# A change to a kernel

A Trainium2 kernel in raw Bass. Each change is traced through the code before it is run; then its result is given, and at the end why.

## The inputs

From the reference program:

~~~python
D_MODEL = 1024
BATCH = 1
SEQ = 512
DEPTH = 2
HEAD_DIM = 64
ROPE_THETA = 10000.0
NORM_EPS = 1e-6
BLOCK = 128
A_HEADS = 6
IDX_HEADS = 8
IDX_DIM = 64
TOPK_MAX = 256
B_GROUPS = ((128, 1), (512, 4), (2048, 16))
B_HEADS_PER_GROUP = 4
B_HEADS = B_HEADS_PER_GROUP * len(B_GROUPS)
C_HEADS = 8
C_KV_HEADS = 2
C_WINDOW = 128
N_BRANCHES = 3
D_FF = 4 * D_MODEL
IN_WIDTHS = (A_HEADS * HEAD_DIM, HEAD_DIM, HEAD_DIM,
             IDX_HEADS * IDX_DIM, IDX_DIM, IDX_HEADS,
             B_HEADS * HEAD_DIM, B_HEADS * HEAD_DIM, B_HEADS * HEAD_DIM,
             C_HEADS * HEAD_DIM, C_KV_HEADS * HEAD_DIM, C_KV_HEADS * HEAD_DIM,
             N_BRANCHES * D_MODEL)
IN_WIDTH = sum(IN_WIDTHS)
CTX_LEN = 256
GRID_W = 64
FOURIER_WIDTH = D_MODEL // 4
N_FOURIER_HEADS = 4
FOURIER_HEAD_DIM = FOURIER_WIDTH // N_FOURIER_HEADS
V_HEAD_DIM = 64
QK_NOPE_DIM = 64
QK_ROPE_DIM = 32
QK_HEAD_DIM = QK_NOPE_DIM + QK_ROPE_DIM
MLA_WIDTH = N_MLA_HEADS * V_HEAD_DIM
N_MOD = 6
def setup_inputs(seed=0):
    out = dict(first_inputs(seed))
    for name, value in second_inputs(seed + 1).items():
        if name != "x":
            out[name + "_2"] = value
    return out
def setup_inputs(seed=0):
    import zlib
    import numpy as np
    out = dict(_drawn_inputs(seed))
    spreads = {}
    factors = {'idx_k_norm': 3.43,
     'sinks': 8.0,
     'ctx_2': 3.958,
     'g_mix_2': 8.0,
     'b_fourier_2': 8.0,
     'g_q_a_2': 8.0,
     'g_kv_a_2': 8.0,
     'g_ffn_2': 6.681,
     'b_dw_2': 6.765,
     'g_final_2': 2.822}
    for name, (base, spread) in spreads.items():
        noise = np.random.default_rng([zlib.crc32(name.encode()), seed]).standard_normal(out[name].shape)
        drawn = base * np.exp(spread * noise) if base else spread * noise
        out[name] = __import__('jax').numpy.asarray(drawn.astype(out[name].dtype))
    for name, factor in factors.items():
        out[name] = (out[name] * factor).astype(out[name].dtype)
    return out
~~~

## The kernel

This version passes the check below. Parts that the changes do not touch are left out, as marked.

~~~python
from contextlib import ExitStack
import numpy as np
import concourse.bass as bass
from concourse import mybir
P = 128
F32 = mybir.dt.float32
F32R = mybir.dt.float32r
I32 = mybir.dt.int32
ACT = mybir.ActivationFunctionType
ALU = mybir.AluOpType
AX = mybir.AxisListType
D = 1024
KT = D // P
T = 512
QB = T // P
DEPTH = 2
HD = 64
# ... lines 18 to 24 left out
A_HEADS, IDX_HEADS, B_HPG, C_HEADS = 6, 8, 4, 8
# ... lines 26 to 70 left out
def turn_ring():
    at, n = {}, 0
    for u in range(N_UNITS + 1):
# ... lines 74 to 77 left out
        if (ADA_AT.get(u - 1, 0) + 1) % GATHER == 0:
# ... lines 79 to 118 left out
    half = HD // 2
# ... lines 120 to 126 left out
TC = 256
TA = T + TC
# ... lines 129 to 142 left out
    for c, (_, pairs, _) in enumerate(FFN_CHUNKS):
# ... lines 144 to 153 left out
def pieces(l, both=None):
    lat, con = (0, T, 0), (1, TC, T)
    return (lat, con) if (l == 0 if both is None else both) else (lat,)
PIECE = 256
PIECES = (("a", 0, PIECE, 0), ("b", 0, PIECE, PIECE), ("c", 1, TC, T))
def thirds(l, both=None):
# ... lines 160 to 177 left out
def span_of(name):
    return {"a": (PIECE, 0), "b": (PIECE, PIECE), "c": (TC, T), "0": (T, 0), "1": (TC, T)}[name[-1]]
# ... lines 180 to 182 left out
SIDES2 = {l: [(qb, 0) for qb in range(QB)] + [(qb, 1) for qb in range(TC // P if l == 0 else 0)] for l in range(DEPTH)}
UNITS2 = {l: [(p, qb, side) for p in range(PAIRS2) for qb, side in SIDES2[l]] for l in range(DEPTH)}
UNIT2 = {0: 0, 1: len(UNITS2[0])}
def blocks2(l, u):
    return 2 * (TA if UNITS2[l][u][2] == 0 else TC) // P
def fourier_banks(l, side, c):
    return (6, 7) if side == c else (4, 5) if l or side else (0, 1)
def projections(l, p):
    first = ("K", "KC", "QA", "QB") if l == p == 0 else ("QA", "K", "QB", "KC")
    return first + (("VA", "VB", "VC") if p % 2 == 0 else ()) + (("QC",) if l == 0 else ())
# ... lines 193 to 198 stand in the diff
    return PLACES.index((n, place_))
def works(engine, l, p):
    if engine == BY_PE:
        return projections(l, p)
    if engine == BY_ACT:
# ... lines 204 to 207 left out
def rotated_by(l, p, odd=None):
    order = [(0, 0, 0), (0, 1, 1), (0, 1, 0), (0, 2, 0), (1, 0, 0), (1, 1, 1), (1, 1, 0), (1, 2, 1), (1, 2, 0)]
    return order.index((l, p, 0 if odd is None else odd)) + 1
def split_keys(l, p, odd=None):
    order = [(0, 0, 1), (0, 1, 0), (0, 2, 0), (1, 0, 1), (1, 1, 1), (1, 1, 0), (1, 2, 1), (1, 2, 0)]
    return max(n + 1 for n, one in enumerate(order) if one[:2] == (l, p) and odd in (None, one[2]))
def values_of(buf, p, name):
    first, last = VALUES[name]
    return buf[:, first:last + 1, (p % 4) * 2 * VH:((p % 4) + 2) * 2 * VH]
# ... lines 217 to 222 left out
def turn_ring_2():
    at, copied, chunk, counts = {}, [], {}, {"ACT": 0, "DVE": 0}
    def place_(key, engine):
        at[key] = len(copied)
        counts[engine] += 1
        copied.append((engine, counts[engine]))
    for l in range(DEPTH):
        for u in range(len(UNITS2[l]) + 1):
            if u < len(UNITS2[l]):
                for c in range(blocks2(l, u) // 4):
                    chunk[l, u, c] = len(chunk)
                    place_(("T", l, u, c), "ACT" if c else "DVE")
    return at, copied, chunk
RING2, COPIED2, CHUNK2 = turn_ring_2()
# ... lines 237 to 243 left out
def shape_constants_2():
# ... lines 245 to 254 left out
    ropes = np.concatenate([table, np.ones((P, TC), np.float32)], axis=1)
    ropes[0:64], ropes[96:P, T:] = 1.0, 0.0
    def dft(n, reps=1):
        a = 2.0 * np.pi * ((np.arange(n)[:, None] * np.arange(n)[None, :]) % n) / n
        return np.cos(a), np.sin(a)
    c64, s64 = dft(64)
# ... lines 261 to 263 left out
    for n in (T, TC):
        c, s_ = dft(n)
        scale = 1.0 / np.sqrt(n * 64.0)
        both = np.stack([c * scale, -s_ * scale], axis=1)
# ... lines 268 to 271 left out
def place(nc, at, name, shape, dt=F32):
    return nc.alloc_sbuf_tensor_at(name, shape, dt, offset=at), (at + 4 * int(np.prod(shape[1:])) + 31) // 32 * 32
# ... lines 274 to 277 left out
def two_stacks(nc, io, out):
    m, s = Names(), Names()
    with ExitStack() as ctx:
        at = 16512
        m.hT, at = place(nc, at, "hT", [P, KT, T])
        m.wst, at = place(nc, at, "wst", [P, 2, SLAB])
        m.whi, at = place(nc, at, "whi", [P, 2, SLAB], F32R)
        m.wlo, at = place(nc, at, "wlo", [P, 2, SLAB], F32R)
        m.xh, at = place(nc, at, "xh", [P, KT, T], F32R)
        m.xl, at = place(nc, at, "xl", [P, KT, T], F32R)
        m.cst, at = place(nc, at, "cst", [P, 258 + 2 * GATHER])
        m.sm1, at = place(nc, at, "sm1", [P, 75])
        m.nsink, m.rden, m.nmax = m.sm1[:, 42:58], m.sm1[:, 58:66], m.sm1[:, 66:70]
        m.mods, at = place(nc, at, "mods", [P, DEPTH, 6 * KT * 2])
        region = at = beside_weights(at)
        m.cosT, at = place(nc, region, "cosT", [P, T])
        m.sinT, at = place(nc, at, "sinT", [P, T])
        m.masks, at = place(nc, at, "masks", [P, MASKS])
        a_area = at = beside_weights(at)
        m.AQ, at = place(nc, at, "AQ", [P, 3, T])
        m.AK, at = place(nc, at, "AK", [P, T])
        iq_area = at
        m.IQ, at = place(nc, at, "IQ", [P, 4, T])
        ik_area = at
        m.IK, at = place(nc, at, "IK", [P, T])
        m.VC, at = place(nc, at, "VC", [P, QB, 2 * HD])
        m.VA, at = place(nc, at, "VA", [P, QB, HD])
        m.IW, at = place(nc, at, "IW", [P, QB, IDX_HEADS])
        cq_area = at
        m.CQ, at = place(nc, at, "CQ", [P, 4, T])
        m.CK, at = place(nc, at, "CK", [P, T])
        ma_area = at
        m.MA, at = place(nc, at, "MA", [P, 1152])
        m.ikraw, _ = place(nc, ma_area, "ikraw", [P, T])
        m.iknorm, _ = place(nc, ma_area + 2048, "iknorm", [P, T])
        m.OC, _ = place(nc, iq_area, "OC", [P, 4, T])
        m.OB, _ = place(nc, ik_area, "OB", [P, 2, T])
        m.OA, _ = place(nc, cq_area, "OA", [P, 3, T])
        m.mh, _ = place(nc, a_area, "mh", [P, KT, T], F32R)
        m.ml, _ = place(nc, a_area + 16384, "ml", [P, KT, T], F32R)
        b_area = at = beside_weights(at)
        assert a_area + 32768 <= b_area
        m.BQK, at = place(nc, at, "BQK", [P, 12, T])
        m.VB, at = place(nc, at, "VB", [P, QB, 12 * HD])
        m.oh, _ = place(nc, b_area, "oh", [P, 9, T], F32R)
        m.ol, _ = place(nc, b_area + 18432, "ol", [P, 9, T], F32R)
        m.uh, _ = place(nc, b_area, "uh", [P, KT, T], F32R)
        m.ul, _ = place(nc, b_area + 16384, "ul", [P, KT, T], F32R)
        work = at
        m.S4, at = place(nc, at, "S4", [P, 4, 4 * P])
        m.PT, at = place(nc, at, "PT", [P, 5, 4 * P])
        m.rows, at = place(nc, at, "rows", [P, 256])
        m.Rs, at = place(nc, at, "Rs", [P, 2, P])
        m.den, at = place(nc, at, "den", [P, 8])
        m.top8, at = place(nc, at, "top8", [P, 3, 8])
        m.cs, at = place(nc, at, "cs", [P, KT, 64])
        m.rstd, at = place(nc, at, "rstd", [P, T])
        m.rtok, at = place(nc, at, "rtok", [P, QB])
        m.warm, at = place(nc, at, "warm", [P, 1])
        assert at <= 229376, at
        m.R, _ = place(nc, work, "R", [P, 2, T])
        m.xs, _ = place(nc, work + 4096, "xs", [P, 2, T])
        m.xc, _ = place(nc, work + 8192, "xc", [P, T])
        m.sg, _ = place(nc, work, "sg", [P, 6, T])
        m.mt, _ = place(nc, work + 12288, "mt", [P, 2, T])
        m.mtmp, _ = place(nc, work + 16384, "mtmp", [P, T])
        m.ur, _ = place(nc, work, "ur", [P, 2, T])
        m.us, _ = place(nc, work + 4096, "us", [P, 2, T])
        m.sq, _ = place(nc, work + 10240, "sq", [P, 2, T])
        m.vT, _ = place(nc, work + 10240, "vT", [P, 2, T])
        m.cosR, _ = place(nc, work + 14336, "cosR", [P, T])
        m.sinR, _ = place(nc, work + 16384, "sinR", [P, T])
        m.gsum, _ = place(nc, work + 14336, "gsum", [P, T])
        m.gsq, _ = place(nc, work + 16384, "gsq", [P, T])
        m.rik, _ = place(nc, work + 18432, "rik", [P, T])
        m.posi, _ = place(nc, work, "posi", [P, P], I32)
        m.ang, _ = place(nc, work + 512, "ang", [P, P])
        m.turns, _ = place(nc, work + 1024, "turns", [P, 2, P])
        m.red, _ = place(nc, work + 2048, "red", [P, 2, P])
        m.tab, _ = place(nc, work + 18432, "tab", [P, 2, P])
        m.cT, at = place(nc, region, "cT", [P, KT, TC])
        m.xch, at = place(nc, at + 64, "xch", [P, KT, TC], F32R)
        v_area = at - 4 * KT * TC
        m.V4, _ = place(nc, v_area, "V4", [P, 6, 2 * HG * VH])
        m.csq, _ = place(nc, at, "csq", [P, KT, TC])
        m.xcl, at = place(nc, at, "xcl", [P, KT, TC], F32R)
        m.sm2, at = place(nc, at, "sm2", [P, SMALL2])
        m.mod, at = place(nc, at, "mod", [P, DEPTH, 6, KT, 2])
        m.G, at = place(nc, at, "G", [P, DEPTH, 2, KT, 2])
        m.gG, at = place(nc, at, "gG", [P, KT])
        m.g2, at = place(nc, at, "g2", [P, KT])
        m.ropes, at = place(nc, at, "ropes", [P, TA])
        base2 = at = beside_weights(at)
        m.fT, at = place(nc, at, "fT", [P, 2, TA])
        assert at <= b_area
        m.crstd, _ = place(nc, base2, "crstd", [P, TC])
        m.cxn, _ = place(nc, base2 + 1024, "cxn", [P, 2, TC])
        o_area = at
        m.OT2, at = place(nc, at, "OT2", [P, PAIRS2, TA])
        m.cqr, _ = place(nc, o_area, "cqr", [P, 3, TA])
        m.ckvr, _ = place(nc, o_area + 9216, "ckvr", [P, TA])
        m.krr, _ = place(nc, o_area + 12288, "krr", [P, 2, TA])
        m.f2h, _ = place(nc, o_area, "f2h", [P, 2, TA], F32R)
        m.f2l, _ = place(nc, o_area + 6144, "f2l", [P, 2, TA], F32R)
        c_area = at
        m.cqh, at = place(nc, at, "cqh", [P, 3, TA], F32R)
        m.cql, at = place(nc, at, "cql", [P, 3, TA], F32R)
        m.ckvh, at = place(nc, at, "ckvh", [P, TA], F32R)
        m.ckvl, at = place(nc, at, "ckvl", [P, TA], F32R)
        m.dft, _ = place(nc, c_area, "dft", [P, 2 * P + QB * 2 * T + 2 * 2 * TC])
        w2_area = at
        m.S2, at = place(nc, at, "S2", [P, 4, TA])
        m.PT2, at = place(nc, at, "PT2", [P, 5, 4 * P])
        m.Rs2, at = place(nc, at, "Rs2", [P, 2, P])
        m.none, at = place(nc, at, "none", [P, 1])
        qs0, at = place(nc, at, "qs0", [P, T])
        ko1_area = at
        ko1, at = place(nc, at, "ko1", [P, TA])
        m.den2, at = place(nc, at, "den2", [P, 8])
# ... lines 397 to 399 left out
        qol1, _ = place(nc, at - 4 * T, "qol1", [P, T], F32R)
        m.roots, at = place(nc, at, "roots", [P, 4, QB])
        m.both, at = place(nc, at, "both", [P, 3, QB])
        m.warm2, at = place(nc, at, "warm2", [P, 1])
        assert at <= 229344, at
# ... lines 405 to 410 stand in the diff
        m.Qh, at = place(nc, x_area, "Qh", [P, 2, TA], F32R)
        m.Ql, at = place(nc, at, "Ql", [P, 2, TA], F32R)
        m.Kh, at = place(nc, at, "Kh", [P, 2, TA], F32R)
        m.Kl, at = place(nc, at, "Kl", [P, 2, TA], F32R)
        m.Qoh, _ = place(nc, at, "Qoh", [P, 2, TA], F32R)
# ... lines 416 to 428 left out
        m.gch, at = place(nc, at + 64, "gch", [P, KT, TC], F32R)
        m.gcl, at = place(nc, at, "gcl", [P, KT, TC], F32R)
# ... lines 431 to 435 left out
        n_area = w2_area + 64
        m.sq2, _ = place(nc, n_area, "sq2", [P, 2, T])
        m.sum2, _ = place(nc, w2_area + 12288, "sum2", [P, TA])
# ... lines 439 to 484 left out
        s.dft_in = sem("dft_in")
# ... lines 486 to 491 left out
        s.t2_done, s.r2_done, s.r2_copied = sem("t2_done"), sem("r2_done"), sem("r2_copied")
        s.t2_dve, s.t2_act, s.pv2_done = sem("t2_dve"), sem("t2_act"), sem("pv2_done")
        s.rden2_ready, s.o2_ready = sem("rden2_ready"), sem("o2_ready")
        s.oth_ready, s.mixed = sem("oth_ready"), sem("mixed")
        s.ab_done, s.ab_copied = sem("ab_done"), sem("ab_copied")
        s.f2_done, s.f2_copied = sem("f2_done"), sem("f2_copied")
        s.f2h_ready = sem("f2h_ready")
        s.f2_split, s.f2_sum = sem("f2_split"), sem("f2_sum")
# ... lines 500 to 520 left out
        def query(l, p, odd):
            slot = p % 2
            if odd:
                return (m.Qoh[:, slot, :], m.Qol[slot]) if l and p else (m.Qo[:, slot, :],)
            return (m.Qh[:, slot, :], m.Ql[:, slot, :]) if p else (m.Qw,)
        def key(l, p, odd):
            slot = p % 2
# ... lines 528 to 533 stand in the diff
        def hold(engine, sem, value):
            engine.wait_ge(sem, value)
            engine.sem_inc(s.held, 1)
        @block.sync
        def _(sp):
            sp.dma_start(m.posi[:, :], io["pos"]).then_inc(s.pos_in, 16)
# ... lines 540 to 574 left out
        def _(pe):
# ... lines 576 to 585 left out
            def products(out, kts, late, weights, head, tail, opens=True, closes=True, between=None):
                late_from = min([k_late for k_late, _, _ in late], default=KT)
                first_ones, last_ones = [k for k in kts if k < late_from], [k for k in kts if k >= late_from]
                for n, k in enumerate(first_ones):
                    pe.matmul(out, weights(m.whi, k), head(k), start=opens and n == 0, stop=False)
# ... lines 591 to 594 left out
                for k in first_ones:
                    last = pe.matmul(out, weights(m.wlo, k), head(k), start=False,
                                     stop=closes and k == list(kts)[-1])
                for n, k in enumerate(last_ones):
# ... lines 599 to 601 left out
                    pe.matmul(out, weights(m.whi, k), head(k), start=opens and n == 0 and not first_ones,
                              stop=False)
                    pe.matmul(out, weights(m.whi, k), tail(k), start=False, stop=False)
                    last = pe.matmul(out, weights(m.wlo, k), head(k), start=False,
# ... lines 606 to 659 left out
            def turn(l, u, c):
# ... lines 661 to 673 left out
            def dilated(l, u):
                _, r, i = UNITS[u]
                first = ((0, 0, 0, 64), (0, 1, 64, 96), (0, 2, 96, 128), (1, 1, 32, 64), (1, 2, 64, 96), (1, 3, 96, 128))
                for c in range(2):
                    pe.wait_ge(s.t_copied, l * RING1 + RING["T", u, c] + 1)
                    parts = [(0,) + part for part in first] if c == 0 else [(1, 0, r, 0, P), (2, 1, r, 0, P)]
                    for n, (g, b, v, q0, q1) in enumerate(parts):
                        for par in range(2):
                            head, last = (g * B_HPG + 2 * i + par) * HD, n == len(parts) - 1
                            mm = pe.matmul(ps[6][HD * par:HD * (par + 1), q0:q1], m.VB[:, v, head:head + HD],
# ... lines 684 to 745 left out
            def attention(l):
                done_steps = 0
                for u in range(N_UNITS + 1):
# ... lines 749 to 760 left out
                    for c in range(min(2, chunks_of(u)) if u < N_UNITS else 0):
                        turn(l, u, c)
# ... lines 763 to 769 left out
                    for c in range(2, chunks_of(u) if u < N_UNITS else 0):
                        turn(l, u, c)
                    if u:
                        denominators(l, u - 1)
                    if (ADA_AT.get(u - 1, 0) + 1) % GATHER == 0:
# ... lines 775 to 789 left out
            for l in range(DEPTH):
# ... lines 791 to 836 left out
                for t in range(12):
                    if t % 2 == 0:
                        slab_split(slab0 + SL_B + t // 2)
                    bank_free({0: FR_A + 9, 1: FR_A + 10}.get(t, FR_B + t))
# ... lines 841 to 937 left out
                def up(q, i):
                    for sl in range(2):
                        slab_split(slab0 + SL_MLP + 8 * q + 2 * i + sl)
                        for t in range(2):
                            first = isinstance(q, int) and isinstance(i, int) and q == i == sl == t == 0
                            late = [(k, s.x_ready, (l * NORMS1 + 1) * KT + k + 1) for k in range(KT)] if first else ()
# ... lines 944 to 946 left out
                            if first:
# ... lines 948 to 966 left out
                for q in range(2, 4 if l + 1 == DEPTH else 2):
                    for i in range(2):
                        up(q, i)
                    if q == 2:
                        pe.wait_ge(s.n_sum, 1)
                        pe.matmul(ps[4][:, 0:TC], ones, m.csq[:, 0, :], start=True, stop=True
# ... lines 973 to 1044 left out
            for l in range(DEPTH):
                tl = tiles2(l)
                lat_con = pieces(l)
# ... lines 1048 to 1051 left out
                def win_tile(t, sl, col, side, between=None):
                    n = TC if side else T
# ... lines 1054 to 1072 left out
                if l == 0:
                    pe.wait_ge(s.n_x, NORMS2["mix0c"][1] + KT)
                    for sl in range(2):
                        slabw(S2_WIN + sl)
                        for g in range(2):
                            win_tile(t + 2 * sl + g, sl, g * P, 1, {(0, 1): first_sums, (1, 0): first_spread}.get((sl, g)))
# ... lines 1079 to 1114 left out
                units, unit0 = UNITS2[l], UNIT2[l]
                def project(p, n):
# ... lines 1117 to 1134 left out
                    if name[0] == "Q":
                        heads, w, c0 = {"QA": ((0,), T, 0), "QB": ((1,), T, 0), "QC": ((0, 1), TC, T)}[name]
                        for i, par in enumerate(heads):
# ... lines 1138 to 1145 left out
                    if name[0] == "K":
                        c0, w = (T, TC) if name == "KC" else (0, T)
# ... lines 1148 to 1162 left out
                def logits(u, par):
                    p, qb, side = units[u]
# ... lines 1165 to 1186 left out
                def turn(u, c):
                    at = RING2["T", l, u, c]
# ... lines 1189 to 1197 left out
                    last.then_inc(s.t2_done, 1)
                def weighted(u):
                    p, qb, side = units[u]
# ... lines 1201 to 1203 left out
                    n = blocks2(l, u)
                    for b in range(n):
                        c, par = b // 4, b % 2
                        if b % 4 == 0:
                            copied2(pe, RING2["T", l, u, c])
# ... lines 1209 to 1220 left out
                    last.then_inc(s.r2_done, 1)
                for n in range(4):
                    project(0, n)
                pe.wait_ge(s.acc_free, tl["four"] - FREE_OFF + 4)
                for par in range(2):
# ... lines 1226 to 1274 stand in the diff
                    for side, n, _ in lat_con:
                        last = columns2((tl["wout"] + ns * h + side) % 4, slot_out, kts, h * P, 256, *x_of(side), n, **part)
                        if part["closes"]:
                            done2(last)
                slot = slabw(S2_FOUR)
                slab_rest()
                slot_out = slabw(S2_WOUT)
                ns, t = len(lat_con), tl["four"]
                pe.wait_ge(s.mixed, 16 * l + 6 * ns)
                wout(0, range(2, KT), opens=True, closes=False)
                hold(pe, s.f2_split, 4 if l == 0 else 6)
                for c in range(2):
                    for side, n, c0 in lat_con:
                        done2(columns2(4 + ns * c + side, slot, range(2), c * P, 256, lambda k: m.f2h[:, k, c0:c0 + n],
# ... lines 1289 to 1291 left out
                pe.wait_ge(s.mixed, 16 if l == 0 else 24)
# ... lines 1293 to 1312 left out
                for c, (_, pairs, first) in enumerate(FFN_CHUNKS):
                    ns = len(lat_con)
                    def up(i):
                        t = tl[f"up{c}"]
                        opening = c == 0 and isinstance(i, int)
                        if opening:
                            latent_tiles(t, [lambda: slabw(first), lambda: slabw(first + 1)],
# ... lines 1320 to 1322 left out
                        for side, n, _ in lat_con:
                            for sl in range(0 if not (opening and side == 0) else 2, 2):
                                slot = slabw(first + sl, i, 2) if side == 0 else slab2(l, first + sl)[1]
# ... lines 1326 to 1332 left out
                    order = closing(l) if c == len(FFN_CHUNKS) - 1 else [
                        (g, *piece, "") for g in range(KT) for piece in lat_con]
# ... lines 1335 to 1343 left out
                    for at, (g, side, n, c0, part) in enumerate(order):
                        slot = closing_slab(first + pairs, g, part)
# ... lines 1346 to 1367 left out
        def _(act):
            def split(slab, slot, turn, tiles):
                act.wait_ge(s.loaded[slot], 16 * (turn + 1))
                if tiles is not None:
                    act.wait_ge(s.acc_ready, tiles)
                act.activation(m.whi[:, slot, :], m.wst[:, slot, :], ACT.Copy).then_inc(s.hi_ready, 1)
            def swap_halves(rope, tile_count, src, rows=P, xs=None):
# ... lines 1375 to 1378 left out
                for a in range(0, rows, 64):
                    act.activation(xs[a:a + 32, :], src[a + 32:a + 64, :], ACT.Copy)
                    last = act.activation(xs[a + 32:a + 64, :], src[a:a + 32, :], ACT.Copy)
# ... lines 1382 to 1385 left out
            def head(k, gain):
                act.activation(m.xh[:, k, :], m.hT[:, k, :], ACT.Copy, scale=m.sm1[:, gain + k:gain + k + 1]
                               ).then_inc(s.xh_ready, 1)
# ... lines 1389 to 1397 left out
            def copies(l, u, chunks):
                for c in chunks:
# ... lines 1400 to 1404 left out
                    act.activation(m.PT[:, (CHUNK0[u] + c) % 5, 0:w], ps[4 + at % 2][:, 0:w], ACT.Copy
                                   ).then_inc(s.t_copied, 1)
            def denominators(l, u):
# ... lines 1408 to 1411 left out
                act.activation(m.Rs[:, u % 2, :], ps[6][:, P:2 * P], ACT.Copy).then_inc(s.rs_copied, 1)
            def modulation(l, u):
                k = ADA_AT.get(u - 1, 0)
                if (k + 1) % GATHER == 0:
# ... lines 1416 to 1420 left out
                    act.activation(mods[:, 0, :, :], cols[:, 0, :, :], ACT.Copy)
                    act.activation(mods[:, 1, :, :], cols[:, 1, :, :], ACT.Copy).then_inc(s.t_copied, 1)
                if u in ADA_AT:
# ... lines 1424 to 1427 left out
                    if (k + 1) % GATHER == 0:
                        act.activation(m.rows[:, :], ps[7][:, 0:256], ACT.Copy).then_inc(s.rows_copied, 1)
# ... lines 1430 to 1434 left out
            def heads2(name, ks):
                (number, k0, kt), (n, c0) = NORMS2[name], span_of(name)
                l, side = int(name[-2]) if name[-1] in "ab" else int(name[-2]), int(c0 == T)
                for k in ks:
# ... lines 1439 to 1444 left out
                    else:
                        dst = m.cqh[:, k, c0:c0 + n] if kt == 3 else m.ckvh[:, c0:c0 + n]
                        ins = act.activation(dst, src, ACT.Copy)
# ... lines 1448 to 1453 left out
            act.activation(m.whi[:, 0, halves[0]], m.wst[:, 0, halves[0]], ACT.Copy).then_inc(s.first_hi, 1)
            act.wait_ge(s.gain_in, 16)
            for k in range(KT):
                if k == 2:
                    act.wait_ge(s.loaded[0], 16)
                    act.activation(m.whi[:, 0, halves[1]], m.wst[:, 0, halves[1]], ACT.Copy).then_inc(s.hi_ready, 1)
                if k % 2 == 0:
                    act.wait_ge(s.h_in[k // 2], 16)
                head(k, 0)
# ... lines 1463 to 1468 left out
            for l in range(DEPTH):
# ... lines 1470 to 1534 left out
                for u in range(N_UNITS + 1):
# ... lines 1536 to 1546 left out
                    if u in HALVES_AT:
# ... lines 1548 to 1550 left out
                        act.activation(m.oh[:, j, :], out_of(j), ACT.Copy).then_inc(s.oh_ready, 1)
                act.wait_ge(s.o_ready, (l + 1) * N_UNITS)
                for j in range(3):
                    act.activation(m.oh[:, j, :], out_of(j), ACT.Copy).then_inc(s.oh_ready, 1)
                act.wait_ge(s.t_copied, (l + 1) * RING1)
                act.sem_inc(s.mods_ready, 1)
                with act.Fori(0, 2) as jp:
                    for half in range(2):
# ... lines 1559 to 1568 left out
                        for t in range(2):
                            act.wait_ge(s.mt_ready, l * 8 + 4 * jp + 2 * half + t + 2)
                            act.activation(m.mh[:, bass.ds(4 * jp + 2 * half + t, 1), :].rearrange("p a n -> p (a n)"),
                                           m.mt[:, t, :], ACT.Copy).then_inc(s.mh_ready, 1)
                for sl in range(4):
                    for t in range(2):
                        j = 2 * sl + t
                        act.wait_ge(s.acc_free, free0 + FR_WO + j + 5)
                        head(j, 16 + 8 * l)
# ... lines 1578 to 1583 left out
                for q in range(4):
# ... lines 1585 to 1592 left out
                    for sl in range(4):
                        if q == 3 and l + 1 < DEPTH:
                            for t in range(2):
                                j = 2 * sl + t
                                act.wait_ge(s.acc_free, free0 + FR_MLP + 16 * q + 8 + j + 5)
                                head(j, 8 * (l + 1))
# ... lines 1599 to 1607 left out
            act.sem_inc(s.ab_copied, 2)
            for l in range(DEPTH):
                tl = tiles2(l)
                lat_con = pieces(l)
                ns = len(lat_con)
# ... lines 1613 to 1618 left out
                def next_quarter(c, tiles, quarter):
                    if l == DEPTH - 1 and c + 2 >= SLABS2:
                        return
                    slab, slot, turn = slab2(l, c + 2)
                    if quarter == 0:
                        act.wait_ge(s.loaded[slot], 16 * (turn + 1))
                        act.wait_ge(s.acc_ready, tiles)
                    cols = slice(quarter * SLAB // 4, (quarter + 1) * SLAB // 4)
                    ins = act.activation(m.whi[:, slot, cols], m.wst[:, slot, cols], ACT.Copy)
# ... lines 1628 to 1703 left out
                def rotated_keys(p, heads):
                    for odd in heads:
                        act.activation(key(l, p, odd)[0][64:P, :], m.krr[64:P, 0, :], ACT.Copy, scale=SM
# ... lines 1707 to 1710 left out
                units, unit0 = UNITS2[l], UNIT2[l]
                def projected(p, n):
                    name = projections(l, p)[n]
                    if name in works(SPLIT, l, p):
                        act.wait_ge(s.p2_dve, projected_by(BY_DVE, l, p, n + 1))
                        c0, w = (T, TC) if name == "QC" else (0, T)
                        head = query(l, p, int(name == "QB"))[0]
                        act.activation(head[:, c0:c0 + w], m.qs[projected_by(SPLIT, l, p, n) % 2][:, 0:w], ACT.Copy
# ... lines 1719 to 1723 left out
                    if name[0] == "K":
                        c0, w = (T, TC) if name == "KC" else (0, T)
                        for odd in range(2):
                            ins = act.activation(key(l, p, odd)[0][0:64, c0:c0 + w],
                                                 bank[64 * odd:64 * (odd + 1), 0:w], ACT.Copy, scale=SM)
                    elif name == "VC":
                        ins = act.activation(values_of(m.V4, p, name), bank[:, :].rearrange("p (b n) -> p b n", b=2),
                                             ACT.Copy)
                    ins.then_inc(s.p2_act, 1)
                def next_group(p, half):
                    number, slot, turn = slab2(l, S2_HG + p // 2 + 2)
                    cols = slice(half * SLAB // 2, (half + 1) * SLAB // 2)
                    if half == 0:
                        act.wait_ge(s.loaded[slot], 16 * (turn + 1))
# ... lines 1738 to 1741 left out
                    ins = act.activation(m.whi[:, slot, cols], m.wst[:, slot, cols], ACT.Copy)
                    if half:
                        ins.then_inc(s.hi_ready, 1)
                def exponential(u, par):
                    w, unit = blocks2(l, u) // 2 * P, unit0 + u
# ... lines 1747 to 1752 left out
                def copy(u, c):
                    at, chunk = RING2["T", l, u, c], CHUNK2[l, u, c]
                    act.wait_ge(s.t2_done, at + 1)
                    if chunk >= 5:
                        act.wait_ge(s.pv2_done, 2 * (chunk - 4))
                    act.activation(m.PT2[:, chunk % 5, :], ps[4 + at % 2][:, :], ACT.Copy).then_inc(s.t2_act, 1)
                def denominators(u):
                    unit = unit0 + u
                    act.wait_ge(s.r2_done, unit + 1)
# ... lines 1762 to 1767 stand in the diff
                        act.wait_ge(s.kr_ready, l + 1)
                        rotated_keys(0, (0,))
                for par in range(2):
                    exponential(0, par)
                for n in range(4, len(projections(l, 0))):
                    projected(0, n)
                for u in range(len(units) + 1):
                    p, n = divmod(u, len(SIDES2[l]))
# ... lines 1776 to 1789 stand in the diff
                        projected(p + 1, here["end"])
                    if u < 2:
                        rotated_keys(1, (1 - u,))
                    if u == len(SIDES2[l]):
                        act.wait_ge(s.l2_done, 2 * (unit0 + u))
# ... lines 1795 to 1798 left out
                        next_group(p, n)
                    if p == PAIRS2 - 1 and n == 0:
                        act.dma_start(m.dft[:, :], io["c_dft"]).then_inc(s.dft_in, 16)
                act.wait_ge(s.o2_ready, unit0 + len(units))
                heads = [(j, side, w, c0) for j in range(6) for side, w, c0 in lat_con]
# ... lines 1804 to 1832 stand in the diff
                        act.wait_ge(s.acc_ready, t + 1)
                        bf = m.sm2[:, C2["b_f"] + 2 * l + c:C2["b_f"] + 2 * l + c + 1]
                        act.activation(x_dst(side)(c), ps[4 + ns * c + side][:, 0:n], ACT.Identity, bias=bf
                                       ).then_inc(s.oth_ready, 1)
                        t += 1
                next2(S2_FOUR, t)
                closing_work(S2_WOUT, tl["wout"], f"ffn{l}")
                for c, (pair0, pairs, first) in enumerate(FFN_CHUNKS):
                    with act.Fori(0, pairs // 2) as i:
                        for side, n, c0 in lat_con:
                            for sl in range(2):
# ... lines 1844 to 1854 left out
                                if side == ns - 1:
                                    next2(first + sl, tl[f"up{c}"] + 4 * side + 2 * sl + 2 + 4 * ns * i, i, 2)
# ... lines 1857 to 1861 left out
                                act.activation((m.gch if side else m.gh)[:, bass.ds(u, 1), :].rearrange("p a n -> p (a n)"),
                                               m.gu[:, 0:n], ACT.Copy).then_inc(s.gh_ready, 1)
                    down = first + pairs
# ... lines 1865 to 1872 left out
        def _(dve):
# ... lines 1874 to 1931 left out
            def normed_input(name):
# ... lines 1933 to 1937 left out
                if kt == KT:
# ... lines 1939 to 1944 left out
                    head, tail = (lambda k: a[:, k, o:o + n]), (lambda k: b[:, k, o:o + n])
                elif kt == 3:
                    src, gain = (lambda k: m.cqr[:, k, c0:c0 + n]), (
                        lambda k: m.sm2[:, C2["g_q"] + 3 * l + k:C2["g_q"] + 3 * l + k + 1])
                    head, tail = (lambda k: m.cqh[:, k, c0:c0 + n]), (lambda k: m.cql[:, k, c0:c0 + n])
                else:
                    src, gain = (lambda k: m.ckvr[:, c0:c0 + n]), (
                        lambda k: m.sm2[:, C2["g_kv"] + l:C2["g_kv"] + l + 1])
                    head, tail = (lambda k: m.ckvh[:, c0:c0 + n]), (lambda k: m.ckvl[:, c0:c0 + n])
# ... lines 1954 to 1958 left out
                for k in range(kt):
# ... lines 1960 to 1966 left out
                    if kt == KT:
                        last = STT(tail(k), xn(k), m.mod[:, l, 3 * which, k, side:side + 1], head(k).bitcast(F32),
                                   ALU.add, ALU.subtract)
                    else:
                        last = TT(tail(k), xn(k), head(k).bitcast(F32), ALU.subtract)
# ... lines 1972 to 2066 left out
            def select(l, where):
                for qbs in SELECT_AT.get(where, ()):
# ... lines 2069 to 2356 left out
            for l in range(DEPTH):
                tl = tiles2(l)
                lat_con = pieces(l)
                ns = len(lat_con)
# ... lines 2361 to 2366 left out
                def evict(t, c, side):
                    n, c0 = (TC, T) if side else (T, 0)
                    ready(t)
                    bank = ps[t % 4]
                    if c < 6:
                        dst = m.cqr[:, c, c0:c0 + n] if c < 3 else (
                            m.ckvr[:, c0:c0 + n] if c == 3 else m.fT[:, c - 4, c0:c0 + n])
# ... lines 2374 to 2384 left out
                def key_squares(side):
                    n, c0 = (TC, T) if side else (T, 0)
                    dve.drain()
                    TT(m.sum2[:, c0:c0 + n], m.ckvr[:, c0:c0 + n], m.ckvr[:, c0:c0 + n], ALU.mult).then_inc(s.n_sum, 1)
                def query_squares(side):
                    n, c0 = (TC, T) if side else (T, 0)
# ... lines 2391 to 2476 left out
                units, unit0 = UNITS2[l], UNIT2[l]
                def projected(p, n):
# ... lines 2479 to 2486 left out
                    if name[0] == "Q":
                        whole = m.qs[projected_by(SPLIT, l, p, n) % 2]
                        if name == "QC":
                            TT(query(l, p, 1)[0][:, T:TA], bank[:, TC:2 * TC], m.ropes[:, T:TA], ALU.mult)
                            to = whole[:, 0:TC] if p else query(l, p, 0)[0][:, T:TA]
                            ins = TT(to, bank[:, 0:TC], m.ropes[:, T:TA], ALU.mult)
# ... lines 2493 to 2512 left out
                def tails():
                    while unsplit:
                        p, n = unsplit.pop(0)
                        name = projections(l, p)[n]
                        c0, w = (T, TC) if name[1:] == "C" else (0, T)
                        if name[0] == "K":
                            bank = ps[7]
                            dve.wait_ge(s.p2_act, projected_by(BY_ACT, l, p, n + 1))
                            for odd in range(l + 1):
                                hi, lo = (part[0:64, c0:c0 + w] for part in key(l, p, odd))
                                ins = STT(lo, bank[64 * odd:64 * (odd + 1), 0:w], SM, hi.bitcast(F32), ALU.mult,
# ... lines 2524 to 2530 left out
                def key_tails(p, odd):
                    dve.wait_ge(s.kr_hi, rotated_by(l, p, odd))
                    hi, lo = (part[64:P, :] for part in key(l, p, odd))
                    STT(lo, m.krr[64:P, 0, :], SM, hi.bitcast(F32), ALU.mult, ALU.subtract).then_inc(s.kr_lo, 1)
                def maximum(u, par):
                    w, unit, at = blocks2(l, u) // 2 * P, unit0 + u, 2 * (u % 2) + par
                    if u >= 2:
                        dve.wait_ge(s.t2_done, RING2["T", l, u - 2, blocks2(l, u - 2) // 4 - 1] + 1)
# ... lines 2539 to 2546 left out
                def copy(u):
                    at, chunk = RING2["T", l, u, 0], CHUNK2[l, u, 0]
                    dve.wait_ge(s.t2_done, at + 1)
# ... lines 2550 to 2552 left out
                def normalized(u):
                    p, qb, side = units[u]
                    c0 = side * T + qb * P
                    dve.wait_ge(s.pv2_done, 2 * (CHUNK2[l, u, blocks2(l, u) // 4 - 1] + 1))
# ... lines 2557 to 2565 left out
                for u in range(len(units) + 1):
                    p, n = divmod(u, len(SIDES2[l]))
                    here = {place_: project_at(l, p + 1, n, place_) for place_ in ("mid", "end")}
                    if u + 1 < len(units):
                        maximum(u + 1, 0)
                    if u < len(units):
# ... lines 2572 to 2574 left out
                    if u + 1 < len(units):
# ... lines 2576 to 2598 left out
                mixed = iter([(j, *piece) for j in range(6) for piece in lat_con])
                f = 4 * l
                for side, w, c0 in lat_con:
                    for j, to, n, o in [piece for _, piece in zip(range(2 * w // P), mixed)]:
                        head, tail = x_pair(to)
                        dve.wait_ge(s.oth_ready, at_ + 1)
                        TT(tail(2 + j), m.OT2[:, j, o:o + n], head(2 + j).bitcast(F32), ALU.subtract
                           ).then_inc(s.mixed, 1)
                        at_ += 1
                    half = w // 2
                    for c in range(2):
                        even, odd = ps[fourier_banks(l, side, c)[0]], m.fw[:, c, :]
                        dve.drain()
                        dve.wait_ge(s.f2_copied, f + 1)
                        dve.wait_ge(s.f2_done, 2 * f + 2)
                        TT(m.f2[:, c, 0:half + 1], even[:, 0:half + 1], odd[:, 0:half + 1], ALU.add)
                        TT(m.f2[:, c, half + 1:w], even[:, half - 1:0:-1], odd[:, half - 1:0:-1], ALU.subtract
                           ).then_inc(s.f2_sum, 1)
                        dve.wait_ge(s.f2h_ready, f + 1)
                        TT(m.f2l[:, c, c0:c0 + w], m.f2[:, c, 0:w], m.f2h[:, c, c0:c0 + w].bitcast(F32), ALU.subtract
# ... lines 2619 to 2621 left out
                for c in range(2):
                    bf = m.sm2[:, C2["b_f"] + 2 * l + c:C2["b_f"] + 2 * l + c + 1]
                    for side, n, _ in lat_con:
                        head, tail = x_pair(side)
                        dve.wait_ge(s.oth_ready, at_ + 1)
                        STT(tail(c), ps[4 + ns * c + side][:, 0:n], bf, head(c).bitcast(F32), ALU.add, ALU.subtract
# ... lines 2628 to 2630 left out
                dve.sem_inc(s.mixed, 2 * ns)
# ... lines 2632 to 2698 left out
                for c, (pair0, pairs, first) in enumerate(FFN_CHUNKS):
                    with dve.Fori(0, pairs // 2) as i:
                        for side, n, c0 in lat_con:
                            for sl in range(2):
# ... lines 2703 to 2714 left out
                                if side == ns - 1:
                                    next2(first + sl, i, 2)
# ... lines 2717 to 2724 left out
                    if c == len(FFN_CHUNKS) - 1:
                        closing_residuals(first + pairs, tl[f"down{c}"], 5, "final" if l else "mix1")
                        continue
                    for sl in range(4):
                        for g in range(2):
                            for side, n, c0 in lat_con:
                                gated_residual(tl[f"down{c}"] + sl * 2 * ns + g * ns + side, 5, 2 * sl + g, side, n, c0,
                                               False)
                        next2(first + pairs + sl)
# ... lines 2734 to 2837 left out
~~~

## The check

Each version is built for the chip and then run in the instruction-level simulator with its race detector on. The run must end, and the outputs must be finite and agree with the reference within bounds. A version can fail by a data race, a semaphore race, a deadlock, NaN or inf, wrong values, a read of memory that it has not written, or a refusal by the build. The simulator fills memory that was never written with NaN and refuses most reads of bytes that still belong to an earlier tile.

## Change 1, to the kernel above

~~~diff
--- before.py
+++ after.py
@@ -193,6 +193,14 @@
 BY_ACT, BY_DVE, SPLIT, BY_PE = "read by ScalarE", "read by VectorE", "queries split", "made by TensorE"
 VALUES = {"VA": (0, 1), "VB": (2, 3), "VC": (4, 5)}
 PLACES = [(0, "mid"), (0, "end"), (1, "end"), (2, "mid"), (2, "end"), (3, "mid"), (3, "end"), (4, "mid")]
+CHANNELS = [(0, b, c) for b in range(QB) for c in range(2)] + [(1, b, c) for c in range(2) for b in range(TC // P)]
+AHEAD = 6
+def channels_at(l, u, place_):
+    last = len(UNITS2[l]) - 1
+    if l == 0:
+        return {(last, "start"): (0, 1), (last, "last turn"): (2, 3), (last + 1, "start"): (4, 5)}.get((u, place_), ())
+    return {(last, "start"): (0, 1), (last, "first turn"): (2,), (last, "second turn"): (3,),
+            (last + 1, "start"): (4, 5)}.get((u, place_), ())
 def project_at(l, p, n, place_):
     if p >= PAIRS2 or (n, place_) not in PLACES[:len(projections(l, p))]:
         return None
@@ -405,6 +413,7 @@
         m.AB, _ = place(nc, w2_area, "AB", [P, QB, 2, 2 * P])
         m.f2, _ = place(nc, w2_area + 8192, "f2", [P, 2, T])
         m.fw, _ = place(nc, w2_area + 15360, "fw", [P, 2, T // 2 + 1])
+        m.ABc, _ = place(nc, w2_area + 12288 + 5152, "ABc", [P, TC // P, 2, 2 * P])
         x_area = 16512 + 4 * (KT * T + 6 * SLAB)
         m.Qw, _ = place(nc, x_area, "Qw", [P, TA])
         m.Kw, _ = place(nc, x_area + 4 * 4 * TA, "Kw", [P, TA])
@@ -528,6 +537,10 @@
             if odd:
                 return (m.Koh[slot], m.Kol[:, slot, :]) if l and p else (m.Ko[slot],)
             return (m.Kh[:, slot, :], m.Kl[:, slot, :]) if p else (m.Kw,)
+        def channel_bank(i):
+            return ps[7][:, i % 2 * 2 * P:(i % 2 + 1) * 2 * P] if i < AHEAD else ps[4 + i % 2][:, 0:2 * P]
+        def spectrum(side, b, c):
+            return (m.ABc if side else m.AB)[:, b, c, :]
         def copied2(engine, at):
             by, count = COPIED2[at]
             engine.wait_ge(s.t2_act if by == "ACT" else s.t2_dve, count)
@@ -1226,49 +1239,61 @@
                     logits(0, par)
                 for n in range(4, len(projections(l, 0))):
                     project(0, n)
+                def channels(numbers):
+                    for i in numbers:
+                        side, b, c = CHANNELS[i]
+                        c0 = side * T
+                        pe.wait_ge(s.dft_in, 16 * (l + 1))
+                        pe.wait_ge(s.ab_copied, 12 * l + i + 1)
+                        pe.matmul(channel_bank(i), m.fT[:, c, c0 + b * P:c0 + (b + 1) * P], m.dft[:, 0:2 * P],
+                                  start=True, stop=True).then_inc(s.ab_done, 1)
                 for u in range(len(units) + 1):
                     p, n = divmod(u, len(SIDES2[l]))
                     here = {place_: project_at(l, p + 1, n, place_) for place_ in ("mid", "end")}
                     if u + 1 < len(units):
                         logits(u + 1, 0)
+                    channels(channels_at(l, u, "start"))
                     if u < len(units):
                         turn(u, 0)
+                    channels(channels_at(l, u, "first turn"))
                     if u + 1 < len(units):
                         logits(u + 1, 1)
                     if u < len(units) and blocks2(l, u) > 4:
                         turn(u, 1)
+                    channels(channels_at(l, u, "second turn"))
                     if here["mid"] is not None:
                         project(p + 1, here["mid"])
                     if u < len(units) and blocks2(l, u) > 8:
                         turn(u, 2)
+                    channels(channels_at(l, u, "last turn"))
                     if u:
                         weighted(u - 1)
                         denominators(u - 1)
                     if here["end"] is not None:
                         project(p + 1, here["end"])
                 pe.wait_ge(s.o2_ready, unit0 + len(units))
-                pe.wait_ge(s.dft_in, 16 * (l + 1))
-                n = 0 if l == 0 else 12
-                for side, w, c0 in lat_con:
-                    for b in range(w // P):
-                        for c in range(2):
-                            bank = 4 + n % 2
-                            pe.wait_ge(s.ab_copied, n + 1)
-                            pe.matmul(ps[bank][:, 0:2 * P], m.fT[:, c, c0 + b * P:c0 + (b + 1) * P], m.dft[:, 0:2 * P],
-                                      start=True, stop=True).then_inc(s.ab_done, 1)
-                            n += 1
-                    pe.wait_ge(s.ab_copied, n + 2)
-                    for c in range(2):
-                        nb, off = w // P, 2 * P + side * QB * 2 * T
-                        even, odd = fourier_banks(l, side, c)
-                        if side == c == 1:
-                            pe.wait_ge(s.f2_sum, 1)
-                        for bank, h in ((odd, 1), (even, 0)):
-                            for b in range(nb):
-                                at = off + (2 * b + h) * w
-                                last = pe.matmul(ps[bank][:, 0:w // 2 + 1], m.AB[:, b, c, h * P:(h + 1) * P],
-                                                 m.dft[:, at:at + w // 2 + 1], start=b == 0, stop=b == nb - 1)
-                            last.then_inc(s.f2_done, 1)
+                def positions(side, c, copied):
+                    w = T if side == 0 else TC
+                    pe.wait_ge(s.ab_copied, 12 * l + copied + 2)
+                    nb, off = w // P, 2 * P + side * QB * 2 * T
+                    even, odd = fourier_banks(l, side, c)
+                    if side == c == 1:
+                        pe.wait_ge(s.f2_sum, 1)
+                    for bank, h in ((odd, 1), (even, 0)):
+                        for b in range(nb):
+                            at = off + (2 * b + h) * w
+                            last = pe.matmul(ps[bank][:, 0:w // 2 + 1], spectrum(side, b, c)[:, h * P:(h + 1) * P],
+                                             m.dft[:, at:at + w // 2 + 1], start=b == 0, stop=b == nb - 1)
+                        last.then_inc(s.f2_done, 1)
+                channels((6, 7))
+                positions(0, 0, 8 if l else 7)
+                if l == 0:
+                    channels((8, 9))
+                positions(0, 1, 8)
+                if l == 0:
+                    channels((10, 11))
+                    positions(1, 0, 12)
+                    positions(1, 1, 12)
                 if l == 0:
                     pe.wait_ge(s.f2_sum, 2)
                 def wout(h, kts, **part):
@@ -1762,6 +1787,13 @@
                     if unit >= 2:
                         act.wait_ge(s.o2_ready, unit - 1)
                     act.activation(m.Rs2[:, u % 2, :], ps[6][:, P:2 * P], ACT.Copy).then_inc(s.r2_copied, 1)
+                def spectra(numbers):
+                    for i in numbers:
+                        act.wait_ge(s.ab_done, 12 * l + i + 1)
+                        if i < AHEAD:
+                            u = len(units) - 2
+                            act.wait_ge(s.t2_done, RING2["T", l, u, blocks2(l, u) // 4 - 1] + 1)
+                        act.activation(spectrum(*CHANNELS[i]), channel_bank(i), ACT.Copy).then_inc(s.ab_copied, 1)
                 for n in range(4):
                     projected(0, n)
                     if n == (0 if l else 1):
@@ -1776,14 +1808,17 @@
                     here = {place_: project_at(l, p + 1, n, place_) for place_ in ("mid", "end")}
                     if u + 1 < len(units):
                         exponential(u + 1, 0)
+                    spectra(channels_at(l, u, "start"))
                     if u < len(units) and blocks2(l, u) > 4:
                         copy(u, 1)
+                    spectra(channels_at(l, u, "first turn"))
                     if here["mid"] is not None:
                         projected(p + 1, here["mid"])
                     if u + 1 < len(units):
                         exponential(u + 1, 1)
                     if u < len(units) and blocks2(l, u) > 8:
                         copy(u, 2)
+                    spectra(channels_at(l, u, "second turn") + channels_at(l, u, "last turn"))
                     if u:
                         denominators(u - 1)
                     if here["end"] is not None:
@@ -1804,29 +1839,36 @@
                 def head(h):
                     j, side, w, c0 = heads[h]
                     act.activation(x_dst(side)(2 + j), m.OT2[:, j, c0:c0 + w], ACT.Copy).then_inc(s.oth_ready, 1)
-                n0 = 0 if l == 0 else 12
-                n, f = (0, 0) if l == 0 else (12, 4)
-                for side, w, c0 in lat_con:
-                    for b in range(w // P):
-                        for c in range(2):
-                            act.wait_ge(s.ab_done, n + 1)
-                            act.activation(m.AB[:, b, c, :], ps[4 + n % 2][:, 0:2 * P], ACT.Copy
-                                           ).then_inc(s.ab_copied, 1)
-                            if n - n0 < len(heads):
-                                head(n - n0)
-                            n += 1
+                def odd_part(side, c):
+                    f, half = 4 * l + 2 * side + c, (TC if side else T) // 2 + 1
+                    act.wait_ge(s.f2_done, 2 * f + 1)
+                    if side:
+                        act.wait_ge(s.f2_sum, f - 1)
+                    act.activation(m.fw[:, c, 0:half], ps[fourier_banks(l, side, c)[1]][:, 0:half], ACT.Copy
+                                   ).then_inc(s.f2_copied, 1)
+                def whole_part(side, c, taken):
+                    f, w, c0 = 4 * l + 2 * side + c, TC if side else T, side * T
+                    act.wait_ge(s.mixed, 16 * l + taken)
+                    act.wait_ge(s.f2_sum, f + 1)
+                    act.activation(m.f2h[:, c, c0:c0 + w], m.f2[:, c, 0:w], ACT.Copy).then_inc(s.f2h_ready, 1)
+                first = len(heads) if l else 8
+                spectra((6, 7))
+                for h in range(first):
+                    head(h)
+                if l == 0:
+                    spectra((8, 9))
+                odd_part(0, 0)
+                whole_part(0, 0, first)
+                odd_part(0, 1)
+                if l == 0:
+                    spectra((10, 11))
+                whole_part(0, 1, first)
+                for h in range(first, len(heads)):
+                    head(h)
+                if l == 0:
                     for c in range(2):
-                        half = w // 2 + 1
-                        act.wait_ge(s.f2_done, 2 * f + 1)
-                        if side:
-                            act.wait_ge(s.f2_sum, f - 1)
-                        act.activation(m.fw[:, c, 0:half], ps[fourier_banks(l, side, c)[1]][:, 0:half], ACT.Copy
-                                       ).then_inc(s.f2_copied, 1)
-                        if c == 0:
-                            act.wait_ge(s.mixed, 16 * l + min(len(heads), n - n0))
-                        act.wait_ge(s.f2_sum, f + 1)
-                        act.activation(m.f2h[:, c, c0:c0 + w], m.f2[:, c, 0:w], ACT.Copy).then_inc(s.f2h_ready, 1)
-                        f += 1
+                        odd_part(1, c)
+                        whole_part(1, c, len(heads))
                 t = tl["four"]
                 for c in range(2):
                     for side, n, _ in lat_con:
~~~

### Trace

1. The diff in order.
 - `CHANNELS`, `AHEAD = 6` and `channels_at` set a schedule for the channel transforms.
 - `m.ABc` is placed at w2_area + 17440.
 - `channel_bank` maps i < 6 to halves of `ps[7]`, and later i to `ps[4 + i % 2]`. `spectrum` picks AB or ABc.
 - TensorE: `channels(...)` enters the last attention trips, and `positions` replaces the old loop (`ab_done`, `ab_copied`, `f2_done`).
 - ScalarE: `spectra` enters the same trips. `odd_part` and `whole_part` replace the old loop (`f2_copied`, `f2h_ready`).

2. Space. S2 takes 4·768·4 = 12288 bytes and PT2 takes 12288 to 22528. AB is 0 to 8192, f2 is 8192 to 12288, and fw is 15360 to 17416. ABc takes 2·2·256·4 = 4096 bytes, 17440 to 21536. It lies inside PT2 and clear of fw. ABc is written only for i ≥ 8, after `act.wait_ge(s.o2_ready, unit0 + len(units))`, when PT2 has been read. Layer 1 never uses it. `sum2` ends at 15360. Aliases in the omitted lines cannot be checked.

3. Does an early spectrum overwrite S2 in use? Channel i of side 0 writes AB bytes 1024·i to 1024·i + 1023. For i < 6 that is 0 to 6143, exactly S2 slots 0 and 1. `at = 2 * (u % 2) + par` gives those slots to even units. OT2 is indexed by pair, and the six entries read from it give six pairs, hence 36 and 24 units; the last units are 35 and 23, both odd, using slots 2 and 3. The second to last unit is even. Its final transpose is covered by `act.wait_ge(s.t2_done, RING2["T", l, u, ...] + 1)` with `u = len(units) - 2`. Channels 6 and 7 touch slot 2 only after `o2_ready`. The six-channel limit matches the bytes.

4. Are the inputs there? TensorE waits `dft_in` at 16·(l+1). ScalarE issues the DMA at pair 5, n = 0 (unit 30 or 20), before its first spectrum at 35 or 23. fT was evicted in the projection phase, long before. All operands are F32 in SBUF with output in PSUM, at 256 columns, which is legal.

5. Counts. `act.sem_inc(s.ab_copied, 2)` gives two credits. Channel i waits 12l + i + 1: for i = 0, 1; for i = 1, 2; for i = 2, 3, which is copy 0 finished; for i = 5, 6, which is copy 3 finished. Channel 8 waits 9, copy 6 finished, and reuses bank 4. Channel 11 waits 12, copy 9 finished. In layer 1, channel 0 waits 13 against 14 already present. No byte of a half is overwritten before its copy.

6. Can the early trips deadlock? In layer 1 trip 23 TensorE issues channels 0 and 1, turn 0, channel 2 (after copy 0), turn 1, channel 3 (after copy 1), turn 2, then `weighted(22)`. ScalarE issues spectra 0 and 1, copy(23,1), spectrum 2, copy(23,2), spectrum 3. The chunk wait in copy(23,2) needs the values matmul of (22,0), which TensorE reaches without spectrum 2 or 3. Channels 4 and 5 come in the next trip. In layer 0 trip 35 has one chunk, with 0, 1, then 2, 3 at "last turn", then 4, 5 in trip 36. No cycle appears.

7. The tail. `positions(0, 0, 7)` in layer 0 waits 9, seven copies, and reads spectra 0, 2, 4, 6: enough. It writes banks 6 and 7, where copy 5 is finished. `positions(0, 1, 8)` waits 10 and writes banks 0 and 1. Layer 1 waits 22, all eight, before writing banks 6, 7 or 4, 5. `positions(1, 0, 12)` waits 14, so banks 4 and 5 are released; `positions(1, 1, 12)` also waits `f2_sum` 1 before reusing 6 and 7.

8. Heads and VectorE. Eight heads in layer 0 are pairs 0 to 3, both sides. `whole_part` waits mixed 8 before f2h overwrites OT2 bytes 0 to 6143. VectorE makes eight tails, then the two side-0 sums, then four tails; ScalarE supplies the last four heads after `whole_part(0, 1, 8)`. In layer 1 the base is 12 + 2·2 = 16 and the wait is 22, six heads. `odd_part(1, 0)` waits f2_done 5 and f2_sum 1; `odd_part(1, 1)` waits 7 and 2. fw slots are released in time, and the order closes.

9. Previous tenants of `ps[7]`: pair 5's projections run during pair 4. Key tails are read from `ps[7]`, and pair 5's logits need those operands before trip 35 is reached. The waits inside `logits` are left out, but no projection falls in the last trips.

10. Do channels 0 and 1 share a physical bank while in flight? `ps[7][:, i % 2 * 2 * P:...]` gives columns 0 to 255 and 256 to 511 of one bank, on all 128 partitions. In layer 0 trip 35, channel 0 increments `ab_done` to 1. Channel 1 waits `ab_copied` ≥ 2, met by the starting credits alone, so it runs straight behind. ScalarE's spectrum 0 waits `ab_done` ≥ 1, plus the transposes of unit 34, issued one trip earlier. It may then read columns 0 to 255 while TensorE writes 256 to 511.

11. Does anything order that pair? Channel 1 has no wait on copy 0, and spectrum 0 has none on channel 1 (it would need `ab_done` ≥ 2). The same holds for channel 2, which waits only for copy 0 while spectrum 1 may be reading. The replaced code alternated `ps[4 + n % 2]`, two separate banks, so this credit of two was safe there. The Trainium skill's PSUM page states that a TensorE write and a ScalarE read in one bank and quadrant collide even on disjoint columns, giving an error and wrong reads. Disjoint bytes therefore do not close it.

12. Does `start=True` on channel 1 harm channel 0's data? By the same page it clears only the written bits of the bank, and neither half accumulates further. Values are unharmed by that.

13. Weighing. Counts, aliasing, and the tail's waits close. The open fault is the two-deep credit on two halves of bank 7, an unordered TensorE write against a ScalarE read in the same bank. It is met first in layer 0 trip 35. The forecast is a bank conflict reported as a race; the remaining doubt is whether the detector judges by bank or by bytes, since by bytes everything traced is ordered.

Verdict before the run: it fails with a data race (chance of passing: 42 in 100).

### Result

The version failed with a data race.

~~~text
PsumBankConflict: PSUM bank conflict (core 0): Activation READ(psum) and the earlier PE WRITE(psum) both use PSUM bank 7, partitions 0-31, and nothing orders them: the earlier instruction is PE instruction #10287 and engine Activation is only synchronized with PE instructions through #10286.
Prior Instruction I-11453 :  PE Matmult wait:S[ab_copied]>=2 out=[dt.float32@psum_set+3840:[[4096, 128], [1, 256]]] in=[dt.float32@dft_138_set:[[5376, 128], [1, 256]], dt.float32@fT_125_set+768:[[1536, 128], [1, 128]]] start_tensor_calc=True stop_tensor_calc=True tile_size=(128, 128) tile_position=(0, 0)  update:S[ab_done]++1
Current Instruction I-22156 : ACT Activation wait:S[t2_done]>=83 out=[dt.float32@AB_153_set:[[2048, 128], [1, 256]]] in=[dt.float32@psum_set+3584:[[4096, 128], [1, 256]], 0, 1, 0] func=ActivationFunctionType.Copy  update:S[ab_copied]++1
~~~

## Trying a fix

Steps 10 and 11 found it: PE instruction #10287 is channel 1, waiting only for `ab_copied` >= 2, the starting credits. The Activation read at psum_set+3584 is spectrum 0, synchronized only through #10286, channel 0; both use bank 7.

~~~diff
--- before.py
+++ after.py
@@ -1245,5 +1245,5 @@
                         c0 = side * T
                         pe.wait_ge(s.dft_in, 16 * (l + 1))
-                        pe.wait_ge(s.ab_copied, 12 * l + i + 1)
+                        pe.wait_ge(s.ab_copied, 12 * l + i + (2 if i < AHEAD else 1))
                         pe.matmul(channel_bank(i), m.fT[:, c, c0 + b * P:c0 + (b + 1) * P], m.dft[:, 0:2 * P],
                                   start=True, stop=True).then_inc(s.ab_done, 1)
~~~

Each channel below `AHEAD` now waits for every earlier copy, so neither half of bank 7 is written while the other is read. Channel 6 onwards alternates banks 4 and 5 and keeps its credit. The new risk is a cycle: in layer 1, channel 3 waits for spectrum 2, which ScalarE issues before `copy(23, 2)`, so none appears. Left-out waits and a hidden second fault remain as doubt. Chance of passing: 85 in 100.

The patched version passed the check.

The run confirms that the one changed wait clears the conflict, with no deadlock or second fault in the check; the patched version was not run on a chip. The patch cures the fault: each early channel follows every earlier copy out of bank 7. It keeps the early schedule and gives up the two-deep overlap of channels 0 to 5. Two separate banks in `channel_bank` could keep that overlap if two are free in these trips; the left-out lines do not let this be checked.

## Why change 1 failed

The deciding rule is the simulator's bank rule, and the Trainium skill's PSUM page agrees: a TensorE write and a ScalarE read in one bank and quadrant collide even at disjoint columns, raising an error and mostly returning wrong data. Before the change, `ps[4 + n % 2]` gave the two credits two separate banks. A chip would be exposed to harm whenever the two overlap; not run.

The trace in hindsight. Steps 10 and 11 decided it, and both hold. The recount agrees: 14 turns a pair, 84 in layer 0, unit 34's last being number 83; AB's first six channels fill 6144 bytes.

The result settles the doubt in step 13: for accesses by two different engines in PSUM, the detector judges by bank and quadrant, not by bytes. Step 9 leaned on waits inside `logits` that are left out, and step 2 left aliases in omitted lines open. The hazard that step 11 adds, channel 2 against spectrum 1, was not reported separately; in the patched version channel 2 waits for copy 1 too, so that hazard is gone.

To carry over. When a double buffer with two starting credits moves from two PSUM banks to two halves of one bank, check whether two engines can access the bank at the same time, as when TensorE writes one half while ScalarE reads the other. Disjoint columns do not separate them; the wait must order the whole bank and quadrant.
